# A change to a kernel

A Trainium2 kernel in Tile for eight cores. Each change is traced through the code before it is run; then its result is given, and at the end why.

## The inputs

From the reference program:

~~~python
D_MODEL = 1024
BATCH = 1
SEQ = 1024
DEPTH = 1
HEAD_DIM = 64
N_HEADS_DIL = 8
N_HEADS_SB = 8
D_DIL = N_HEADS_DIL * HEAD_DIM
D_SB = N_HEADS_SB * HEAD_DIM
D_MIX = D_DIL + D_SB
DILATION_PATTERNS = ((128, 1), (512, 4), (2048, 16))
SB_BLOCK = 128
N_GROUPS = 4
EXPERTS_PER_GROUP = 8
N_EXPERTS = N_GROUPS * EXPERTS_PER_GROUP
TOP_K = 2
D_FF_EXPERT = D_MODEL // 2
MOE_BLOCK = 128
NORM_EPS = 1e-6
kernel_name = "hymba_dilated_stickbreak_hmoe_block"
_drawn_inputs = setup_float32
def setup_float32(seed: int = 0) -> dict:
    key = jax.random.key(0)
    ks = jax.random.split(key, 16)
    d = D_MODEL
    def nrm(k, shape, std):
        return jax.random.normal(k, shape, jnp.float32) * std
    return {
        "x": nrm(ks[0], (BATCH, SEQ, d), 1.0),
        "c": nrm(ks[1], (BATCH, d), 1.0),
        "w_ada": nrm(ks[2], (DEPTH, d, 6 * d), 0.5 * d ** -0.5),
        "b_ada": nrm(ks[3], (DEPTH, 6 * d), 0.02),
        "g_mix": 1.0 + nrm(ks[4], (DEPTH, d), 0.02),
        "w_in": nrm(ks[5], (DEPTH, d, 3 * D_MIX), d ** -0.5),
        "g_dil_out": 1.0 + nrm(ks[6], (DEPTH, D_DIL), 0.02),
        "g_sb_out": 1.0 + nrm(ks[7], (DEPTH, D_SB), 0.02),
        "w_out": nrm(ks[8], (DEPTH, D_MIX, d), D_MIX ** -0.5),
        "g_ffn": 1.0 + nrm(ks[9], (DEPTH, d), 0.02),
        "w_group": nrm(ks[10], (DEPTH, d, N_GROUPS), d ** -0.5),
        "w_expert": nrm(ks[11], (DEPTH, d, N_EXPERTS), d ** -0.5),
        "w_gate": nrm(ks[12], (DEPTH, N_EXPERTS, d, D_FF_EXPERT), d ** -0.5),
        "w_up": nrm(ks[13], (DEPTH, N_EXPERTS, d, D_FF_EXPERT), d ** -0.5),
        "w_down": nrm(ks[14], (DEPTH, N_EXPERTS, D_FF_EXPERT, d), D_FF_EXPERT ** -0.5),
        "g_final": 1.0 + nrm(ks[15], (d,), 0.02),
    }
def setup_float32(seed=0):
    import zlib
    import numpy as np
    out = dict(_drawn_inputs(seed))
    spreads = {}
    factors = {'g_mix': 6.093, 'g_dil_out': 8.0, 'g_sb_out': 8.0, 'g_ffn': 6.319, 'g_final': 2.863}
    for name, (base, spread) in spreads.items():
        noise = np.random.default_rng([zlib.crc32(name.encode()), seed]).standard_normal(out[name].shape)
        drawn = base * np.exp(spread * noise) if base else spread * noise
        out[name] = __import__('jax').numpy.asarray(drawn.astype(out[name].dtype))
    for name, factor in factors.items():
        out[name] = (out[name] * factor).astype(out[name].dtype)
    return out
def setup_inputs():
    return {k: jnp.asarray(v).astype(jnp.bfloat16) for k, v in setup_float32(0).items()}
~~~

## The kernel

This version passes the check below. Parts that the changes do not touch are left out, as marked.

~~~python
import math
import ml_dtypes
import numpy as np
import concourse.bass as bass
from concourse import mybir
DT = mybir.dt
F32, F32R, BF16, FP16, I32 = DT.float32, DT.float32r, DT.bfloat16, DT.float16, DT.int32
ACTF = mybir.ActivationFunctionType
ALU = mybir.AluOpType
AX = mybir.AxisListType
GROUPS = [list(range(8))]
EPS = 1e-6
CAP = 128
CORES = ("core_a", "core_b", "hbm")
def input_shard_spec():
    return {
        "w_ada": (None, None, CORES),
        "b_ada": (None, CORES),
        "w_gate": (None, CORES, None, None),
        "w_up": (None, CORES, None, None),
        "w_down": (None, CORES, None, None),
    }
def _log_scale():
    best = None
    for k in range(1024, 2048):
        a = np.float16(k / 1024.0)
        b2, b3 = np.float16(math.log(2) / float(a)), np.float16(math.log(3) / float(a))
        err = max(abs(float(a) * float(b2) / math.log(2) - 1), abs(float(a) * float(b3) / math.log(3) - 1))
        if best is None or err < best[0]:
            best = (err, a, b2, b3)
    return best[1:]
# ... lines 32 to 35 left out
    count = ((dist >= 0) & (dist <= 128)).astype(int)
# ... lines 37 to 42 left out
    ident = np.eye(128)
# ... lines 44 to 64 left out
def kernel(tc, ins, outs):
# ... lines 66 to 73 left out
    pid = nc.sync.partition_id()
    h_dram = nc.dram_tensor("h_all", [1024, 1024], BF16)
    y_dram = nc.dram_tensor("y_all", [1152, 1024], BF16)
    with tc.sbuf_pool(name="keep", bufs=1) as kp, tc.psum_pool(name="ps", bufs=1) as ps:
        pj = tc.alloc_tile_pool(name="pj", bufs=4, space=bass.MemoryType.PSUM)
        def wide(name="wide"):
            return pz.tile([128, 1024], F32, name=name, tag="wide")
        def bank(name, tag="acc", dt=F32):
            return ps.tile([128, 2048 // (4 if dt in (F32, F32R) else 2)], dt, name=name, tag=tag, bufs=2 if tag == "tp" else 1)
        def rsqrt(y, ms, t):
            nc.vector.tensor_scalar(t.bitcast(I32), ms.bitcast(I32), 1, None, op0=ALU.logical_shift_right)
            nc.vector.tensor_scalar(y.bitcast(I32), t.bitcast(I32), -1.0, 1597463007.0, op0=ALU.mult, op1=ALU.add)
            for _ in range(3):
                nc.vector.tensor_mul(t, y, y)
                nc.vector.scalar_tensor_tensor(t, t, -0.5, ms, op0=ALU.mult, op1=ALU.mult)
                nc.vector.scalar_tensor_tensor(y, t, 1.5, y, op0=ALU.add, op1=ALU.mult)
        def inv_rms(pool, name, ss, n, width):
            ms = pool.tile([128, width], F32, name=name + "_ms")
            t = pool.tile([128, width], F32, name=name + "_t")
            y = pool.tile([128, width], F32, name=name)
            nc.vector.tensor_scalar(ms[:], ss, 1.0 / n, EPS, op0=ALU.mult, op1=ALU.add)
            rsqrt(y[:], ms[:], t[:])
            return y
        def keep_warm(dst, n):
            for _ in range(n):
                nc.tensor.matmul(dst[:, 0:512], ident[:], w_out[:, 0, 0:512], start=True, stop=True)
        def load_expert(pool, e, after=None):
            wg = pool.tile([128, 8, 512], BF16, name=f"wg{e}")
            if after is not None:
                nc.gpsimd.tensor_copy(wg[0 : after.shape[0], 0, 0:1], after)
            wu = pool.tile([128, 8, 512], BF16, name=f"wu{e}")
            wd = pool.tile([128, 4, 1024], BF16, name=f"wd{e}")
            nc.sync.dma_start(out=wg[:], in_=ins["w_gate"][0, e].rearrange("(t p) f -> p t f", p=128))
            nc.sync.dma_start(out=wu[:], in_=ins["w_up"][0, e].rearrange("(t p) f -> p t f", p=128))
            nc.sync.dma_start(out=wd[:], in_=ins["w_down"][0, e].rearrange("(t p) f -> p t f", p=128))
            return wg, wu, wd
        ident = kp.tile([128, 128], BF16, name="ident")
        c16 = kp.tile([128, c16_np.shape[1]], BF16, name="c16")
        c32 = kp.tile([128, 129], F32, name="c32")
# ... lines 113 to 119 left out
        ones32 = kp.tile([128, 64], F32, name="ones32")
        nc.vector.memset(ones32[:], 1.0)
        ones16 = kp.tile([128, 128], BF16, name="ones16")
        nc.vector.memset(ones16[:], 1.0)
        ident_r = kp.tile([128, 128], F32R, name="ident_r")
        ones_r = kp.tile([64, 2], F32R, name="ones_r")
        nc.vector.tensor_copy(ones_r[:], ones32[0:64, 0:2])
        modT = kp.tile([128, 48], F32, name="modT")
        vT = kp.tile([128, 40], F32, name="vT")
        s_ffn = kp.tile([128, 8], F32, name="s_ffn")
        gate_mix = kp.tile([128, 1024], F32, name="gate_mix")
        gate_ffn = kp.tile([128, 1024], BF16, name="gate_ffn")
        x_own = kp.tile([128, 1024], BF16, name="x_own")
        xs1 = kp.tile([128, 1024], F32, name="xs1")
        w_out = kp.tile([128, 8, 1024], BF16, name="w_out")
        wr = kp.tile([128, 8, 36], BF16, name="wr")
        sel = kp.tile([32, 4], F32, name="sel")
        info = kp.tile([128, 8, 4, 5], BF16, name="info")
        sel16 = kp.tile([32, 4], BF16, name="sel16")
        gfin = kp.tile([128, 1024], BF16, name="gfin")
        wrs = kp.tile([128, 8, 36], F32, name="wrs")
        lb = kp.tile([128, 36], F32, name="lb")
        wta = kp.tile([32, 8, 2, 128], BF16, name="wta")
        qk = tc.alloc_tile_pool(name="qkv", bufs=1, reuse_waits="tile")
        o_mine = {h: qk.tile([64, 8, 128], F32, name=f"o_{h}") for h in "sd"}
        qa = {h: qk.tile([128, 1024], BF16, name=f"qa_{h}", tag=f"qa_{h}") for h in "sd"}
        ka = {h: qk.tile([128, 1024], BF16, name=f"ka_{h}", tag=f"ka_{h}") for h in "sd"}
        kb = {h: qk.tile([128, 1024], BF16, name=f"kb_{h}", tag=f"kb_{h}") for h in "sd"}
        qb = {"s": qa["s"], "d": qk.tile([128, 1024], BF16, name="qb_d")}
        vs = qk.tile([128, 8, 128], F32R, name="vs", tag="vs")
        vd = qk.tile([128, 8, 128], F32R, name="vd")
        vv = {"s": vs, "d": vd}
        oa_d = qk.tile([64, 8, 128], F32, name="oa_d")
        pr1 = tc.alloc_tile_pool(name="proj", bufs=1, side="right")
        s0 = tc.alloc_tile_pool(name="st0", bufs=1)
        if True:
            v4 = s0.tile([40, 128], BF16, name="v4")
            nc.vector.memset(v4[:], 0.0)
            wa = s0.tile([128, 8, 768], BF16, name="wa")
            wa_src = ins["w_ada"][0].rearrange("(t p) f -> p t f", p=128)
            row = lambda name, p: ins[name][0, :].rearrange("(t p) -> t p", p=p)
            xs = s0.tile([128, 8, 1024], BF16, name="xs")
            x_src = ins["x"][0].rearrange("(t p) d -> p t d", p=128)
            b6 = s0.tile([6, 128], BF16, name="b6")
            nc.sync.dma_start(out=v4[0:8, :], in_=row("c", 128))
            nc.scalar.dma_start(out=ident[:], in_=id_d[:, :])
            nc.sync.dma_start(out=b6[:], in_=row("b_ada", 128))
            nc.sync.dma_start(out=wa[:, 0:4, :], in_=wa_src[:, 0:4, :])
            nc.scalar.dma_start(out=wa[:, 4:8, :], in_=wa_src[:, 4:8, :])
            nc.sync.dma_start(out=c32[:], in_=c32_d[:, 0:129])
            shifts = s0.tile([128, 256], F32, name="shifts")
            step, carry = shifts[:, 0:128], shifts[:, 128:256]
            nc.sync.dma_start(out=v4[8:16, :], in_=row("g_mix", 128))
            nc.scalar.dma_start(out=xs[:, 0:4, :], in_=x_src[:, 0:4, :])
            w = s0.tile([128, 8, 6, 64], BF16, name="w")
            for j, off in enumerate((1536, 2048, 0, 512, 1024, 2560)):
                nc.sync.dma_start(out=w[:, :, j, :], in_=ins["w_in"][0, :, bass.ds(pid * 64 + off, 64)].rearrange("(t p) e -> p t e", p=128))
            nc.gpsimd.memset(qb["d"][64:128, :], 0.0)
            nc.gpsimd.memset(kb["d"][64:128, :], 0.0)
            nc.gpsimd.memset(qb["d"][64:96, :], 1.0)
            s1 = pr1
            xT = s1.tile([128, 8, 1024], BF16, name="xT")
            ss = s0.tile([128, 8], F32, name="ss")
            junk = s0.tile([128, 1024], BF16, name="junk")
            def turn(t):
                xp = bank("xp", "tp", BF16)
                for k in range(8):
                    nc.tensor.transpose(xp[:, 128 * k : 128 * k + 128], xs[:, t, 128 * k : 128 * k + 128], ident[:])
                nc.vector.tensor_copy(xT[:, :, 128 * t : 128 * t + 128], xp[:].rearrange("p (k q) -> p k q", k=8))
# ... lines 189 to 193 left out
            ce = s0.tile([128, 8], F32, name="ce")
# ... lines 195 to 197 left out
            chl = s0.tile([128, 8, 2], BF16, name="chl")
# ... lines 199 to 204 left out
            mine = s0.tile([128, 6], F32, name="mine")
            mview = mps[:, 0:12].rearrange("p (b k) -> p b k", k=2)
            msum = s0.tile([128, 6], F32, name="msum")
# ... lines 208 to 211 left out
            mrow = s0.tile([6, 128], F32, name="mrow")
            nc.vector.tensor_add(mrow[:], m6[0:6, 0:128], b6[:])
            mall = s0.tile([6, 8, 128], F32, name="mall")
            with tc.collective(replica_groups=GROUPS, shared_outs=[mall[:]], sems=1) as cc:
                (recv,) = cc.sems
                inc = cc.remote_dma_broadcast_einops(mall[:], mrow[:], remote_sem=recv, repeat="R p f -> S p R f")
                cc.wait_inc(recv, inc, acquire=[mall[:]])
            nc.gpsimd.tensor_copy(xs[0:6, 4, 0:1], mrow[:, 0:1])
            nc.sync.dma_start(out=xs[:, 4:8, :], in_=x_src[:, 4:8, :])
# ... lines 221 to 240 left out
            tok = s0.tile([128, 8, 4, 3], BF16, name="tok")
            nc.sync.dma_start(out=tok[:], in_=tok_d[:, :, :, :])
            nc.sync.dma_start(out=gfin[:], in_=ins["g_final"][:].unsqueeze(0).to_broadcast([128, 1024]))
            mtp = bank("mtp", "op")
            for r in range(8):
                nc.tensor.transpose(mtp[:, 6 * r : 6 * r + 6], mall[:, r, :], ident32[0:6, 0:6])
            nc.vector.tensor_copy(modT[:], mtp[:, 0:48])
            s_mix = s0.tile([128, 8], F32, name="s_mix")
            nc.vector.scalar_tensor_tensor(s_mix[:], modT[:, 8:16], 1.0, vT[:, 8:16], op0=ALU.add, op1=ALU.mult)
            wh = s1.tile([128, 8, 384], BF16, name="wh")
            wl = s1.tile([128, 8, 384], BF16, name="wl")
            wflat = w[:].rearrange("p t j e -> p t (j e)")
            shl = s0.tile([128, 8, 2], BF16, name="shl")
            nc.vector.tensor_copy(shl[:, :, 0], modT[:, 0:8])
            nc.vector.tensor_sub(shl[:, :, 1], modT[:, 0:8], shl[:, :, 0])
            rbc = s1.tile([128, 1024], F32, name="rbc")
            bqk = s1.tile([128, 2], F32, name="bqk")
            bv = s1.tile([128, 128], F32, name="bv")
            rstd = s1.tile([128, 8], F32, name="rstd")
            half = s0.tile([128, 1], F32, name="half")
            nc.gpsimd.memset(half[:], 1.0)
            nc.gpsimd.memset(half[0:64, :], 0.125)
        def norms(hf):
            tt = slice(4 * hf, 4 * hf + 4)
            ms = s0.tile([128, 4], F32, name="ms", tag="ms", bufs=2)
            t = s0.tile([128, 4], F32, name="mt", tag="mt", bufs=2)
            y = rstd[:, tt]
            nc.vector.tensor_scalar(ms[:], ss[:, tt], 1.0 / 1024, EPS, op0=ALU.mult, op1=ALU.add)
            yield nc.vector.tensor_scalar(t[:].bitcast(I32), ms[:].bitcast(I32), 1, None, op0=ALU.logical_shift_right)
            yield nc.vector.tensor_scalar(y.bitcast(I32), t[:].bitcast(I32), -1.0, 1597463007.0, op0=ALU.mult, op1=ALU.add)
            for _ in range(3):
                yield nc.vector.tensor_mul(t[:], y, y)
                yield nc.vector.scalar_tensor_tensor(t[:], t[:], -0.5, ms[:], op0=ALU.mult, op1=ALU.mult)
                yield nc.vector.scalar_tensor_tensor(y, t[:], 1.5, y, op0=ALU.add, op1=ALU.mult)
        def contract(g, hf, qp, only=None):
            for t in range(8) if only is None else (only,):
                for k, ww in enumerate((wh, wl)):
                    nc.tensor.matmul(qp, ww[:, t, 128 * g : 128 * g + 128], xT[:, t, 512 * hf : 512 * hf + 512], start=t == 0 and k == 0, stop=t == 7 and k == 1)
        def evict(g, h, hf, qp):
            sl = slice(512 * hf, 512 * hf + 512)
            f = pr1.tile([128, 512], F32, name="qkf", tag="qkf", bufs=2)
            nc.vector.tensor_mul(f[:], qp, rbc[:, sl])
            lo, hi = slice(0, 64), slice(64, 128)
            b = bqk[:, g : g + 1]
            nc.scalar.activation(qa[h][lo, sl], f[lo, :], ACTF.Identity, bias=b[lo])
            nc.scalar.activation(ka[h][hi, sl], f[hi, :], ACTF.Identity, bias=b[hi])
            nc.vector.scalar_tensor_tensor(qa[h][hi, sl], f[lo, :], b[lo], qa[h][lo, sl], op0=ALU.add, op1=ALU.subtract)
            if h == "s":
                nc.vector.scalar_tensor_tensor(kb[h][hi, sl], f[hi, :], b[hi], ka[h][hi, sl], op0=ALU.add, op1=ALU.subtract)
                nc.vector.tensor_copy(kb[h][lo, sl], kb[h][hi, sl])
                nc.vector.tensor_copy(ka[h][lo, sl], ka[h][hi, sl])
            else:
                nc.vector.scalar_tensor_tensor(kb[h][lo, sl], f[hi, :], b[hi], ka[h][hi, sl], op0=ALU.add, op1=ALU.subtract)
                nc.gpsimd.tensor_copy(qb[h][lo, sl], qa[h][lo, sl])
                nc.gpsimd.tensor_copy(ka[h][lo, sl], ka[h][hi, sl])
        vlast = qk.tile([64, 8], F32, name="vlast")
        def contract_v(hf, vp):
            for t in range(4):
                tok_t = slice(512 * hf + 128 * t, 512 * hf + 128 * t + 128)
                for k in range(8):
                    nc.tensor.matmul(vp[:, 128 * t : 128 * t + 128], xT[:, k, tok_t], wh[:, k, 256:384], start=k == 0, stop=False)
                    nc.tensor.matmul(vp[:, 128 * t : 128 * t + 128], xT[:, k, tok_t], wl[:, k, 256:384], start=False, stop=k == 7)
        def finish_v(hf, vp):
            tt = slice(4 * hf, 4 * hf + 4)
            for t in range(4 * hf, 4 * hf + 4):
                nc.vector.scalar_tensor_tensor(vf[:, t, :], vp[:, 128 * (t % 4) : 128 * (t % 4) + 128], rstd[:, t : t + 1], bv[:], op0=ALU.mult, op1=ALU.add)
            nc.scalar.copy(vd[:, tt, 64:128], vf[:, tt, 0:64])
            nc.gpsimd.tensor_sub(vd[:, tt, 0:64], vf[:, tt, 0:64], vd[:, tt, 64:128].bitcast(F32))
        def steps(hf):
            tt = slice(4 * hf, 4 * hf + 4)
            dv = bank("dv")
            nc.tensor.matmul(dv[:, 0:256], step, vf[:, tt, 64:128], start=True, stop=False)
            first = 0 if hf else 1
            nc.tensor.matmul(dv[:, 64 * first : 256], carry, vf[:, 4 * hf + first - 1 : 4 * hf + 3, 64:128], start=False, stop=True)
            dvv = dv[:, 0:256].rearrange("p (t e) -> p t e", t=4)
            nc.scalar.copy(vs[:, tt, 64:128], dvv)
            nc.vector.tensor_sub(vs[:, tt, 0:64], dvv, vs[:, tt, 64:128].bitcast(F32))
        def ends():
            vl = bank("vl", "op")
            for t in range(8):
                nc.tensor.matmul(vl[0:64, t : t + 1], vf[:, t, 64:128], ident32[:, 127:128], start=True, stop=True)
            nc.vector.tensor_copy(vlast[:], vl[0:64, 0:8])
        def spread_a(hf):
            rtp = bank("rtp", "op")
            nc.tensor.transpose(rtp[0:4, 0:128], rstd[:, 4 * hf : 4 * hf + 4], ident32)
            rrow = s0.tile([4, 128], F32, name="rrow", tag="rrow", bufs=2)
            nc.vector.tensor_copy(rrow[:], rtp[0:4, 0:128])
            return rrow
        def spread_b(hf, rrow):
            rb = bank("rb")
            for t in range(4):
                nc.tensor.matmul(rb[:, 128 * t : 128 * t + 128], ident32[0:4, t : t + 1].to_broadcast([4, 128]), rrow[:], start=True, stop=True)
            nc.vector.tensor_scalar(rbc[:, 512 * hf : 512 * hf + 512], rb[:], half[:], None, op0=ALU.mult)
        def bias_qk():
            bps = bank("bps", "op")
            for g in range(2):
                for t in range(8):
                    nc.tensor.matmul(bps[:, 2 * g : 2 * g + 2], wflat[:, t, 128 * g : 128 * g + 128], shl[:, t, :], start=t == 0, stop=t == 7)
            bsum = s0.tile([128, 2], F32, name="bsum")
            bview = bps[:, 0:4].rearrange("p (g k) -> p g k", k=2)
            nc.vector.tensor_copy(bsum[:], bview[:, :, 0])
            nc.vector.tensor_add(bqk[:], bview[:, :, 1], bsum[:])
            nc.vector.tensor_scalar(bqk[:], bqk[:], half[:], None, op0=ALU.mult)
        def bias_v():
            bvp = bank("bvp", "op")
            for t in range(8):
                for k in range(2):
                    nc.tensor.matmul(bvp[:, 0:128], shl[:, t, k : k + 1].to_broadcast([128, 128]), wflat[:, t, 256:384], start=t == 0 and k == 0, stop=t == 7 and k == 1)
            nc.scalar.copy(bv[:], bvp[:, 0:128])
        one = lambda name: pj.tile([128, 512], F32, name=name, tag="one", bufs=4)
        q00, q10 = one("q00"), one("q10")
        bias_qk()
        first = norms(0)
        for t in range(8):
            nc.scalar.activation(wh[:, t, :], wflat[:, t, :], ACTF.Copy, scale=s_mix[:, t : t + 1])
            nc.vector.scalar_tensor_tensor(wl[:, t, :], wflat[:, t, :], s_mix[:, t : t + 1], wh[:, t, :], op0=ALU.mult, op1=ALU.subtract)
            if t >= 2:
# ... lines 358 to 361 left out
        for _ in first:
# ... lines 363 to 376 left out
        for _ in second:
            pass
        evict(1, "d", 0, q10[:])
        q01, q11 = one("q01"), one("q11")
        contract(0, 1, q01[:])
        rrow1 = spread_a(1)
        vf = pr1.tile([128, 8, 128], F32, name="vf")
        finish_v(0, vp0)
        contract(1, 1, q11[:])
        spread_b(1, rrow1)
        evict(0, "s", 1, q01[:])
        vp1 = one("vp1")
        contract_v(1, vp1)
        evict(1, "d", 1, q11[:])
        steps(0)
        finish_v(1, vp1)
        steps(1)
        ends()
        nc.gpsimd.tensor_copy(info[:, :, :, 0:3], tok[:])
        nc.gpsimd.tensor_copy(sel16[:], sel[:])
        vps2 = bank("vps2", "acc", BF16)
        nc.tensor.transpose(vps2[:, 0:40], v4[:], ident[0:40, 0:40])
        nc.vector.tensor_copy(vT[:, 16:40], vps2[:, 16:40])
        s0.release()
        manual.__exit__(None, None, None)
        pj.release()
        pz = tc.alloc_tile_pool(name="pz", bufs=2, space=bass.MemoryType.PSUM)
        at = tc.alloc_tile_pool(name="att", bufs=1, reuse_waits="tile")
        zero16 = at.tile([128, 1024], BF16, name="zero16", tag="otmp", bufs=2)
        nc.gpsimd.memset(zero16[:], 0.0)
        nc.sync.dma_start(out=y_dram[:, :].rearrange("(t p) d -> p t d", p=128), in_=zero16[:].unsqueeze(1).to_broadcast([128, 9, 1024]))
        den = at.tile([128, 8], F32, name="den_d")
        state = {}
        def scores(head, i):
            n = 128 * (i + 1)
            z = wide("z")
            q = slice(128 * i, 128 * i + 128)
            for a in range(0, n, 512):
                b = min(a + 512, n)
                last = b == n
                nc.tensor.matmul(z[:, a:b], qa[head][:, q], ka[head][:, a:b], start=True, stop=False)
                nc.tensor.matmul(z[:, a:b], qb[head][:, q], kb[head][:, a:b], start=False, stop=head == "s" and not last)
                if head == "d":
                    m0 = 128 * (7 - i)
                    nc.tensor.matmul(z[:, a:b], ident_a, mask[:, m0 + a : m0 + b], start=False, stop=True)
                elif last:
                    nc.tensor.matmul(z[:, n - 128 : n], ident_a, sbmask, start=False, stop=True)
            state["z", head, i] = z
        def peak(i):
            nm = at.tile([128, 1], F32, name="nm", tag="nm", bufs=4)
            nc.vector.tensor_reduce(nm[:], state["z", "d", i][:, 0 : 128 * (i + 1)], AX.X, ALU.max, negate=True)
            state["m", i] = nm
        def soften(i):
            n = 128 * (i + 1)
            z = state.pop(("z", "d", i))
            wt = at.tile([128, 1024], F32R, name="wt", tag="wt", bufs=3)
            nm = state.pop(("m", i))
            nc.scalar.activation(wt[:, 0:n], z[:, 0:n], ACTF.Exp, bias=nm[:], accum_out=den[:, i : i + 1])
            state["w", "d", i] = wt
        def remain(i):
            n = 128 * (i + 1)
            z = state.pop(("z", "s", i))
            kpt = at.tile([128, 1024], F32, name="kpt", tag="kpt", bufs=2)
            nc.scalar.activation(kpt[:, 0:n], z[:, 0:n], ACTF.Tanh, scale=-0.5)
            nc.gpsimd.tensor_scalar(kpt[:, 0:n], kpt[:, 0:n], 0.5, 0.5, op0=ALU.mult, op1=ALU.add)
            state["k", i] = kpt
        def sticks(i):
            n = 128 * (i + 1)
            kpt = state.pop(("k", i))
            wt = at.tile([128, 1024], F32R, name="wt", tag="wt", bufs=3)
            nc.vector.tensor_tensor_scan(wt[:, 0:n][:, ::-1], kpt[:, 0:n][:, ::-1], kpt[:, 0:n][:, ::-1], 1.0, ALU.mult, ALU.min)
            state["w", "s", i] = wt
        def flip(head, i):
            wt = state.pop(("w", head, i))
            pT = at.tile([128, 8, 128], F32R, name="pT", tag="pT", bufs=3)
# ... lines 452 to 462 left out
        def values(head, i, grp):
# ... lines 464 to 475 left out
            tmp = at.tile([64, 512], F32, name="otmp", tag="otmp", bufs=2)
# ... lines 477 to 483 left out
            else:
# ... lines 485 to 487 left out
                nc.vector.tensor_add(dst, op[0:64, 0:n], tmp[:, 0:n])
        def exchange(dst, src):
            with tc.collective(replica_groups=GROUPS, shared_outs=[dst], sems=1) as cc:
                (recv,) = cc.sems
                inc = cc.remote_dma_broadcast_einops(dst, src, remote_sem=recv, rearrange="R p S f -> S p R f")
                cc.wait_inc(recv, inc, acquire=[dst])
        def mix_operands(oa, sq, og, oh, ol, g0):
            nc.scalar.activation(sq[:], oa[:], ACTF.Square)
            gain = lambda o: vT[0:64, g0 + o : g0 + 8 : 2].unsqueeze(2).to_broadcast([64, 4, 128])
            nc.vector.tensor_mul(og[0:64], oa[:, 0:8:2, :], gain(0))
            nc.vector.tensor_mul(og[64:128], oa[:, 1:8:2, :], gain(1))
            nc.scalar.copy(oh[:], og[:])
            nc.vector.tensor_sub(ol[:], og[:], oh[:])
        def mix_scale(name, pool, sq, tag):
            sp = bank("sp", tag)
            for r in range(8):
                nc.tensor.matmul(sp[:, 0:2], sq[:, r, :], ones_r[:], start=r == 0, stop=r == 7)
            return inv_rms(pool, name, sp[:, 0:1], 512, 1)
        def project_out(dst, oh, ol, j0, sl):
            for k, oo in enumerate((oh, ol)):
                for j in range(4):
                    nc.tensor.matmul(dst, oo[:, j, :], w_out[:, j0 + j, sl], start=k == 0 and j == 0, stop=k == 1 and j == 3)
        def gate_rows():
            ghl = at.tile([128, 3, 8, 2], BF16, name="ghl")
            for g, c0 in enumerate((16, 40, 24)):
                nc.vector.tensor_copy(ghl[:, g, :, 0], modT[:, c0 : c0 + 8])
                nc.vector.tensor_sub(ghl[:, g, :, 1], modT[:, c0 : c0 + 8], ghl[:, g, :, 0])
            for g, dst in enumerate((gate_mix, gate_ffn)):
                for hf in range(2):
                    gp = bank("gp")
                    for t in range(4):
                        for k in range(2):
                            nc.tensor.matmul(gp[:, 128 * t : 128 * t + 128], ghl[:, g, 4 * hf + t, k : k + 1].to_broadcast([128, 128]), ident[:], start=k == 0, stop=k == 1)
                    nc.scalar.copy(dst[:, 512 * hf : 512 * hf + 512], gp[:])
            nc.vector.scalar_tensor_tensor(s_ffn[:], modT[:, 32:40], 1.0, vT[:, 16:24], op0=ALU.add, op1=ALU.mult)
            nc.vector.tensor_mul(wrs[:], wr[:], s_ffn[:].unsqueeze(2).to_broadcast([128, 8, 36]))
            lbp = bank("lbp")
            for t in range(8):
                for k in range(2):
                    nc.tensor.matmul(lbp[:, 0:36], ghl[:, 2, t, k : k + 1].to_broadcast([128, 128]), wr[:, t, :], start=t == 0 and k == 0, stop=t == 7 and k == 1)
            nc.vector.tensor_copy(lb[:], lbp[:, 0:36])
        def after_s():
            oa_s = qk.tile([64, 8, 128], F32, name="oa_s", tag="vs")
            exchange(oa_s[:], o_mine["s"][:])
            state["oa_s"] = oa_s
        def stickbreak_half():
            sq_s = at.tile([64, 8, 128], F32R, name="sq_s", tag="kpt", bufs=2)
            og_s = qk.tile([128, 4, 128], F32, name="og_s", tag="qa_s")
            oh_s = qk.tile([128, 4, 128], BF16, name="oh_s", tag="ka_s")
            ol_s = qk.tile([128, 4, 128], BF16, name="ol_s", tag="kb_s")
# ... lines 538 to 545 left out
        def prefetch():
            ex = tc.alloc_tile_pool(name="ex", bufs=1, side="right", reuse_waits="tile")
            for e in (2, 3):
                experts.append(load_expert(ex, e))
            return ex
        gate_rows()
        groups = {"s": ([0, 1, 2, 3], [4, 5, 6, 7]), "d": ([7, 6, 5, 4], [3, 2], [1, 0])}
# ... lines 553 to 562 left out
        for c in range(8 + lead + 1):
# ... lines 564 to 572 left out
            if s_at(c) is not None:
# ... lines 574 to 590 left out
        mo = tc.alloc_tile_pool(name="cst", bufs=1, reuse_waits="tile")
        sq_d = mo.tile([64, 8, 128], F32R, name="sq_d")
        og_d = mo.tile([128, 4, 128], F32, name="og_d")
        oh_d = mo.tile([128, 4, 128], BF16, name="oh_d")
        ol_d = mo.tile([128, 4, 128], BF16, name="ol_d")
        mix_operands(oa_d, sq_d, og_d, oh_d, ol_d, 24)
        x1 = xs1
        xt = mo.tile([128, 512], F32, name="xt", bufs=2)
        ss2 = mo.tile([128, 2], F32, name="ss2")
        junk2 = mo.tile([128, 512], F32, name="junk2", bufs=2)
        x1T = mo.tile([128, 8, 128], F32, name="x1T")
        yp1 = wide("yp1")
        for hf in range(2):
# ... lines 604 to 614 left out
        ss2s = mo.tile([128, 1], F32, name="ss2s")
# ... lines 616 to 620 left out
        lg = mo.tile([128, 36], F32, name="lg")
        nc.vector.scalar_tensor_tensor(lg[:], lp[:, 0:36], r2[:], lb[:], op0=ALU.mult, op1=ALU.add)
        gm = mo.tile([128, 1], F32, name="gm")
        nc.vector.tensor_reduce(gm[:], lg[:, 0:4], AX.X, ALU.max)
        ge = mo.tile([128, 4], F32, name="ge")
        gs = mo.tile([128, 1], F32, name="gs")
        ngm = mo.tile([128, 1], F32, name="ngm")
        nc.vector.tensor_scalar(ngm[:], gm[:], -1.0, None, op0=ALU.mult)
        nc.scalar.activation(ge[:], lg[:, 0:4], ACTF.Exp, bias=ngm[:], accum_out=gs[:])
        pen = mo.tile([128, 4], F32, name="pen")
        nc.vector.tensor_scalar(pen[:], lg[:, 0:4], gm[:], -1e30, op0=ALU.is_lt, op1=ALU.mult)
        le = mo.tile([128, 32], F32, name="le")
        nc.vector.tensor_tensor(le[:].rearrange("p (g e) -> p g e", g=4), lg[:, 4:36].rearrange("p (g e) -> p g e", g=4), pen[:].unsqueeze(2).to_broadcast([128, 4, 8]), ALU.add)
        top = mo.tile([128, 8], F32, name="top")
        nc.vector.max(top[:], le[:])
        nm1 = mo.tile([128, 1], F32, name="nm1")
        nc.vector.tensor_scalar(nm1[:], top[:, 0:1], -1.0, None, op0=ALU.mult)
        e2 = mo.tile([128, 1], F32, name="e2")
        nc.scalar.activation(e2[:], top[:, 1:2], ACTF.Exp, bias=nm1[:])
        ee = mo.tile([128, 32], F32, name="ee")
        nc.scalar.activation(ee[:], le[:], ACTF.Exp, bias=nm1[:])
        den = mo.tile([128, 1], F32, name="den")
        nc.vector.scalar_tensor_tensor(den[:], e2[:], 1.0, gs[:], op0=ALU.add, op1=ALU.mult)
        nc.vector.reciprocal(den[:], den[:])
        wt32 = mo.tile([128, 32], F32, name="wt32")
# ... lines 646 to 649 left out
        wtm = mo.tile([32, 2, 128], BF16, name="wtm")
        nc.vector.tensor_copy(wtm[:, 0, :], wtp[0:32, 0:128])
        nc.vector.tensor_sub(wtm[:, 1, :], wtp[0:32, 0:128], wtm[:, 0, :])
        warm = mo.tile([1, 1], F32, name="warm")
        nc.scalar.activation(warm[:], wt32[0:1, 0:1], ACTF.Silu)
        with tc.collective(replica_groups=GROUPS, shared_outs=[wta[:]], sems=1) as cc:
            (recv,) = cc.sems
            inc = cc.remote_dma_broadcast_einops(wta[:].rearrange("p r k f -> p r (k f)"), wtm[:].rearrange("p k f -> p (k f)"), remote_sem=recv, repeat="R p f -> S p R f")
            cc.wait_inc(recv, inc, acquire=[wta[:]])
        xn = mo.tile([128, 1024], BF16, name="xn")
        nc.vector.tensor_copy(xn[0:32, 0:1], wtm[:, 1, 0:1])
        nc.vector.tensor_scalar(xn[:], x1[:], r2[:], None, op0=ALU.mult)
        with tc.collective(replica_groups=GROUPS, shared_outs=[h_dram[:, :]], sems=1) as cc:
            (recv,) = cc.sems
            inc = cc.remote_dma_broadcast_einops(h_dram[:, :], xn[:], remote_sem=recv, repeat="R p f -> S (R p) f")
            cc.wait_inc(recv, inc, acquire=[h_dram[:, :]])
        mo.release()
        qk.release()
        mo = tc.alloc_tile_pool(name="moe", bufs=1, reuse_waits="tile")
# ... lines 669 to 675 left out
        mk16 = mo.tile([128, 8, 4], BF16, name="mk16")
        nc.vector.tensor_scalar(mk16[:], wv[:, :, 0, :], 0.0, None, op0=ALU.is_gt)
        off = mo.tile([128, 8, 4], F32, name="off")
# ... lines 679 to 686 left out
        pos = mo.tile([128, 8, 4], F32, name="pos")
        posf = pos[:].rearrange("p c e -> p (c e)")
        posb = mo.tile([128, 8, 4], BF16, name="posb")
        nc.vector.tensor_sub(posb[:].rearrange("p c e -> p (c e)"), pp[:, 0:32], off[:].rearrange("p c e -> p (c e)"))
        def run_round(pool, most):
            for e in range(4):
                ph = pool.tile([128, 8, 128], BF16, name="ph", tag="ph", bufs=min(most, 2))
                nc.vector.tensor_tensor(ph[:], slots.unsqueeze(1).to_broadcast([128, 8, 128]), posb[:, :, e].unsqueeze(2).to_broadcast([128, 8, 128]), ALU.is_equal)
                ip = bank("ip", "op")
                for c in range(8):
                    nc.tensor.matmul(ip[:, 0:5], ph[:, c, :], info[:, c, e, :], start=c == 0, stop=c == 7)
                src_row = pool.tile([128, 1], I32, name="src_row", tag="src_row", bufs=min(most, 4))
                iraw = pool.tile([128, 5], F32, name="iraw", tag="iraw", bufs=min(most, 4))
                nc.vector.tensor_copy(iraw[:], ip[:, 0:5])
                nc.vector.scalar_tensor_tensor(src_row[:], iraw[:, 1:2], 128.0, iraw[:, 0:1], op0=ALU.mult, op1=ALU.add)
                row = pool.tile([128, 1], F32, name="row", tag="row", bufs=min(most, 4))
                nc.vector.scalar_tensor_tensor(row[:], iraw[:, 1:2], 128.0, iraw[:, 0:1], op0=ALU.mult, op1=ALU.add)
                pad = pool.tile([128, 1], F32, name="pad", tag="pad", bufs=min(most, 4))
                nc.vector.scalar_tensor_tensor(pad[:], iraw[:, 2:3], spare, spare, op0=ALU.mult, op1=ALU.subtract)
                dst_row = pool.tile([128, 1], I32, name="dst_row", tag="dst_row", bufs=min(most, 4))
                nc.vector.tensor_sub(dst_row[:], row[:], pad[:])
                wslot = pool.tile([128, 1], F32, name="wslot", tag="wslot", bufs=min(most, 4))
                nc.vector.tensor_add(wslot[:], iraw[:, 3:4], iraw[:, 4:5])
                yield e, src_row, dst_row, wslot
        def block(pool, most, e, src_row, dst_row, wslot):
            if True:
                xg = pool.tile([128, 1024], BF16, name="xg", tag="xg", bufs=min(most, 4))
                nc.gpsimd.indirect_dma_start(out=xg[:], out_offset=None, in_=h_dram[:, :], in_offset=bass.IndirectOffsetOnAxis(ap=src_row[:], axis=0))
                xgp = bank("xgp", "tp", BF16)
                for k in range(8):
                    nc.tensor.transpose(xgp[:, 128 * k : 128 * k + 128], xg[:, 128 * k : 128 * k + 128], ident[:])
                xgT = pool.tile([128, 8, 128], BF16, name="xgT", tag="xgT", bufs=min(most, 2))
                for k in range(8):
                    src = xgp[:, 128 * k : 128 * k + 128]
                    if k % 2:
                        nc.scalar.activation(xgT[:, k, :], src, ACTF.Identity, scale=s_ffn[:, k : k + 1], bias=modT[:, 24 + k : 25 + k])
                    else:
                        nc.vector.tensor_scalar(xgT[:, k, :], src, s_ffn[:, k : k + 1], modT[:, 24 + k : 25 + k], op0=ALU.mult, op1=ALU.add)
                wg, wu, wd = experts[e]
                gu = wide("gu")
                for m, ww in enumerate((wg, wu)):
                    for f in range(4):
                        o = 512 * m + 128 * f
                        for k in range(8):
                            nc.tensor.matmul(gu[:, o : o + 128], ww[:, k, 128 * f : 128 * f + 128], xgT[:, k, :], start=k == 0, stop=k == 7)
                sg = pool.tile([128, 512], F32, name="sg", tag="sg", bufs=min(most, 2))
                nc.scalar.activation(sg[:], gu[:, 0:512], ACTF.Silu)
                hT = pool.tile([128, 4, 128], BF16, name="hT", tag="hT", bufs=min(most, 2))
                nc.vector.tensor_mul(hT[:].rearrange("p f s -> p (f s)"), gu[:, 512:1024], sg[:])
                y = pool.tile([128, 1024], BF16, name="y", tag="y", bufs=min(most, 2))
                for hf in range(2):
                    sl = slice(512 * hf, 512 * hf + 512)
                    yw = bank("yw", "acc")
                    for f in range(4):
                        nc.tensor.matmul(yw[:], hT[:, f, :], wd[:, f, sl], start=f == 0, stop=f == 3)
                    if hf:
                        nc.scalar.activation(y[:, sl], yw[:], ACTF.Copy, scale=wslot[:])
                    else:
                        nc.vector.tensor_scalar(y[:, sl], yw[:], wslot[:], None, op0=ALU.mult)
                nc.gpsimd.indirect_dma_start(out=y_dram[:, :], out_offset=bass.IndirectOffsetOnAxis(ap=dst_row[:], axis=0), in_=y[:], in_offset=None, compute_op=ALU.add)
        for n, slot in enumerate(list(run_round(mo, 4))):
            if n == 0:
                manual.__exit__(None, None, None)
            block(mo, 4, *slot)
        nc.vector.tensor_sub(posf, pp[:, 0:32], off[:].rearrange("p c e -> p (c e)"))
        cmax = mo.tile([128, 1], F32, name="cmax")
# ... lines 753 to 755 left out
        extra = kp.tile([1, 1], I32, name="extra")
        nc.vector.tensor_copy(extra[:], cmax[0:1, :])
        n_extra = nc.values_load(extra[0:1, 0:1], min_val=0, max_val=1024 // CAP)
        with tc.If(n_extra > 0):
            with tc.For_i(0, n_extra, 1):
                nc.vector.tensor_scalar(posf, posf, -float(CAP), None, op0=ALU.add)
                nc.vector.tensor_copy(posb[:], pos[:])
                with tc.sbuf_pool(name="again", bufs=1) as again:
                    for slot in run_round(again, 1):
                        block(again, 1, *slot)
        yall = mo.tile([128, 8, 1024], BF16, name="yall", tag="big")
        with tc.collective(replica_groups=GROUPS, shared_outs=[yall[:]], shared_ins=[y_dram[:, :]], sems=1) as cc:
            (recv,) = cc.sems
            inc = cc.remote_dma_broadcast_einops(yall[:], y_dram[0:1024, :].rearrange("(s p) f -> p s f", p=128), remote_sem=recv, rearrange="R p S f -> S p R f")
            cc.wait_inc(recv, inc, acquire=[yall[:]], acquire_for_writing=[y_dram[:, :]])
        x2 = mo.tile([128, 1024], F32, name="x2")
        ss3 = mo.tile([128, 2], F32, name="ss3")
        sq3 = mo.tile([128, 512], BF16, name="sq3")
        for hf in range(2):
            sl = slice(512 * hf, 512 * hf + 512)
            for n in (4, 2, 1):
                nc.vector.tensor_add(yall[:, 0:n, sl], yall[:, 0:n, sl], yall[:, n : 2 * n, sl])
            nc.vector.tensor_mul(x2[:, sl], yall[:, 0, sl], gate_ffn[:, sl])
            nc.vector.tensor_add(x2[:, sl], x2[:, sl], x1[:, sl])
            nc.scalar.activation(sq3[:], x2[:, sl], ACTF.Square, accum_out=ss3[:, hf : hf + 1])
        ss3s = mo.tile([128, 1], F32, name="ss3s")
        nc.vector.tensor_add(ss3s[:], ss3[:, 0:1], ss3[:, 1:2])
        r3 = inv_rms(mo, "r3", ss3s[:], 1024, 1)
        fin = mo.tile([128, 1024], BF16, name="fin")
        nc.vector.scalar_tensor_tensor(fin[:], x2[:], r3[:], gfin[:], op0=ALU.mult, op1=ALU.mult)
        every = mo.tile([128, 8, 1024], BF16, name="every", tag="big")
        with tc.collective(replica_groups=GROUPS, shared_outs=[every[:]], sems=1) as cc:
            (recv,) = cc.sems
            inc = cc.remote_dma_broadcast_einops(every[:], fin[:], remote_sem=recv, repeat="R p f -> S p R f")
            cc.wait_inc(recv, inc, acquire=[every[:]])
        for j in range(4):
            (nc.sync if j % 2 else nc.scalar).dma_start(out=outs[0][0].rearrange("(r p) f -> p r f", p=128)[:, 2 * j : 2 * j + 2, :], in_=every[:, 2 * j : 2 * j + 2, :])
# ... lines 793 to 796 left out
~~~

## The check

Each version is built for the chip and then run in the instruction-level simulator with its race detector on. The run must end, and the outputs must be finite and agree with the reference within bounds. A version can fail by a data race, a semaphore race, a deadlock, NaN or inf, wrong values, a read of memory that it has not written, or a refusal by the build. The simulator fills memory that was never written with NaN and refuses most reads of bytes that still belong to an earlier tile. Tile gives a tile its slot at its first write; tiles of one tag take their slots in the order in which the code first writes them, while other ready work may be reordered; a deadlock over slots is found when the kernel is built.

## Change 1, to the kernel above

~~~diff
--- before.py
+++ after.py
@@ -3,6 +3,8 @@
 import numpy as np
 import concourse.bass as bass
 from concourse import mybir
+from concourse.libnrt import CoreAddress, get_dma_mask_from_physical
+from concourse.replica_groups import logical_to_physical_core_id
 DT = mybir.dt
 F32, F32R, BF16, FP16, I32 = DT.float32, DT.float32r, DT.bfloat16, DT.float16, DT.int32
 ACTF = mybir.ActivationFunctionType
@@ -94,9 +96,9 @@
             nc.vector.tensor_scalar(ms[:], ss, 1.0 / n, EPS, op0=ALU.mult, op1=ALU.add)
             rsqrt(y[:], ms[:], t[:])
             return y
-        def keep_warm(dst, n):
+        def keep_warm(dst, src, n):
             for _ in range(n):
-                nc.tensor.matmul(dst[:, 0:512], ident[:], w_out[:, 0, 0:512], start=True, stop=True)
+                nc.tensor.matmul(dst[:, 0:512], ident[:], src, start=True, stop=True)
         def load_expert(pool, e, after=None):
             wg = pool.tile([128, 8, 512], BF16, name=f"wg{e}")
             if after is not None:
@@ -163,14 +165,14 @@
             b6 = s0.tile([6, 128], BF16, name="b6")
             nc.sync.dma_start(out=v4[0:8, :], in_=row("c", 128))
             nc.scalar.dma_start(out=ident[:], in_=id_d[:, :])
+            nc.sync.dma_start(out=wa[:, 0:4, :], in_=wa_src[:, 0:4, :])
             nc.sync.dma_start(out=b6[:], in_=row("b_ada", 128))
-            nc.sync.dma_start(out=wa[:, 0:4, :], in_=wa_src[:, 0:4, :])
             nc.scalar.dma_start(out=wa[:, 4:8, :], in_=wa_src[:, 4:8, :])
             nc.sync.dma_start(out=c32[:], in_=c32_d[:, 0:129])
             shifts = s0.tile([128, 256], F32, name="shifts")
             step, carry = shifts[:, 0:128], shifts[:, 128:256]
             nc.sync.dma_start(out=v4[8:16, :], in_=row("g_mix", 128))
-            nc.scalar.dma_start(out=xs[:, 0:4, :], in_=x_src[:, 0:4, :])
+            nc.sync.dma_start(out=xs[:, 0:4, :], in_=x_src[:, 0:4, :])
             w = s0.tile([128, 8, 6, 64], BF16, name="w")
             for j, off in enumerate((1536, 2048, 0, 512, 1024, 2560)):
                 nc.sync.dma_start(out=w[:, :, j, :], in_=ins["w_in"][0, :, bass.ds(pid * 64 + off, 64)].rearrange("(t p) e -> p t e", p=128))
@@ -241,6 +243,9 @@
             tok = s0.tile([128, 8, 4, 3], BF16, name="tok")
             nc.sync.dma_start(out=tok[:], in_=tok_d[:, :, :, :])
             nc.sync.dma_start(out=gfin[:], in_=ins["g_final"][:].unsqueeze(0).to_broadcast([128, 1024]))
+            one = lambda name: pj.tile([128, 512], F32, name=name, tag="one", bufs=4)
+            q00, q10 = one("q00"), one("q10")
+            keep_warm(q00, xs[:, 0, 0:512], 3)
             mtp = bank("mtp", "op")
             for r in range(8):
                 nc.tensor.transpose(mtp[:, 6 * r : 6 * r + 6], mall[:, r, :], ident32[0:6, 0:6])
@@ -308,7 +313,7 @@
             nc.gpsimd.tensor_sub(vd[:, tt, 0:64], vf[:, tt, 0:64], vd[:, tt, 64:128].bitcast(F32))
         def steps(hf):
             tt = slice(4 * hf, 4 * hf + 4)
-            dv = bank("dv")
+            dv = bank("dv", "tp")
             nc.tensor.matmul(dv[:, 0:256], step, vf[:, tt, 64:128], start=True, stop=False)
             first = 0 if hf else 1
             nc.tensor.matmul(dv[:, 64 * first : 256], carry, vf[:, 4 * hf + first - 1 : 4 * hf + 3, 64:128], start=False, stop=True)
@@ -347,9 +352,9 @@
                 for k in range(2):
                     nc.tensor.matmul(bvp[:, 0:128], shl[:, t, k : k + 1].to_broadcast([128, 128]), wflat[:, t, 256:384], start=t == 0 and k == 0, stop=t == 7 and k == 1)
             nc.scalar.copy(bv[:], bvp[:, 0:128])
-        one = lambda name: pj.tile([128, 512], F32, name=name, tag="one", bufs=4)
-        q00, q10 = one("q00"), one("q10")
+        keep_warm(q00, xs[:, 0, 0:512], 4)
         bias_qk()
+        keep_warm(q00, xs[:, 0, 0:512], 3)
         first = norms(0)
         for t in range(8):
             nc.scalar.activation(wh[:, t, :], wflat[:, t, :], ACTF.Copy, scale=s_mix[:, t : t + 1])
@@ -382,16 +387,16 @@
         rrow1 = spread_a(1)
         vf = pr1.tile([128, 8, 128], F32, name="vf")
         finish_v(0, vp0)
-        contract(1, 1, q11[:])
-        spread_b(1, rrow1)
-        evict(0, "s", 1, q01[:])
         vp1 = one("vp1")
         contract_v(1, vp1)
-        evict(1, "d", 1, q11[:])
+        spread_b(1, rrow1)
+        finish_v(1, vp1)
+        evict(0, "s", 1, q01[:])
+        contract(1, 1, q11[:])
         steps(0)
-        finish_v(1, vp1)
         steps(1)
         ends()
+        evict(1, "d", 1, q11[:])
         nc.gpsimd.tensor_copy(info[:, :, :, 0:3], tok[:])
         nc.gpsimd.tensor_copy(sel16[:], sel[:])
         vps2 = bank("vps2", "acc", BF16)
@@ -514,14 +519,16 @@
                 nc.vector.tensor_sub(ghl[:, g, :, 1], modT[:, c0 : c0 + 8], ghl[:, g, :, 0])
             for g, dst in enumerate((gate_mix, gate_ffn)):
                 for hf in range(2):
-                    gp = bank("gp")
+                    gp = bank("gp", "op" if hf else "acc")
                     for t in range(4):
                         for k in range(2):
                             nc.tensor.matmul(gp[:, 128 * t : 128 * t + 128], ghl[:, g, 4 * hf + t, k : k + 1].to_broadcast([128, 128]), ident[:], start=k == 0, stop=k == 1)
                     nc.scalar.copy(dst[:, 512 * hf : 512 * hf + 512], gp[:])
+                    if hf:
+                        yield
             nc.vector.scalar_tensor_tensor(s_ffn[:], modT[:, 32:40], 1.0, vT[:, 16:24], op0=ALU.add, op1=ALU.mult)
             nc.vector.tensor_mul(wrs[:], wr[:], s_ffn[:].unsqueeze(2).to_broadcast([128, 8, 36]))
-            lbp = bank("lbp")
+            lbp = bank("lbp", "op")
             for t in range(8):
                 for k in range(2):
                     nc.tensor.matmul(lbp[:, 0:36], ghl[:, 2, t, k : k + 1].to_broadcast([128, 128]), wr[:, t, :], start=t == 0 and k == 0, stop=t == 7 and k == 1)
@@ -548,7 +555,7 @@
             for e in (2, 3):
                 experts.append(load_expert(ex, e))
             return ex
-        gate_rows()
+        gates = gate_rows()
         groups = {"s": ([0, 1, 2, 3], [4, 5, 6, 7]), "d": ([7, 6, 5, 4], [3, 2], [1, 0])}
         group = {(h, i): g for h in "sd" for g in groups[h] for i in g}
         lead = 1
@@ -570,6 +577,9 @@
             if s_at(c + 1) is not None:
                 scores("s", s_at(c + 1))
                 remain(s_at(c + 1))
+            if c < 2:
+                for _ in range(2 if c else 1):
+                    next(gates, None)
             if s_at(c) is not None:
                 sticks(s_at(c))
             if d_at(c - 1) is not None:
@@ -744,10 +754,16 @@
                     else:
                         nc.vector.tensor_scalar(y[:, sl], yw[:], wslot[:], None, op0=ALU.mult)
                 nc.gpsimd.indirect_dma_start(out=y_dram[:, :], out_offset=bass.IndirectOffsetOnAxis(ap=dst_row[:], axis=0), in_=y[:], in_offset=None, compute_op=ALU.add)
+                return y
         for n, slot in enumerate(list(run_round(mo, 4))):
             if n == 0:
                 manual.__exit__(None, None, None)
-            block(mo, 4, *slot)
+            y_last = block(mo, 4, *slot)
+        eps = mo.tile([128, 1], F32, name="eps")
+        nc.vector.memset(eps[:], EPS)
+        root = mo.tile([128, 1], F32, name="root")
+        nc.scalar.activation(root[0:1, :], y_last[0:1, 0:1], ACTF.Square)
+        nc.scalar.activation(root[0:1, :], root[0:1, :], ACTF.Sqrt)
         nc.vector.tensor_sub(posf, pp[:, 0:32], off[:].rearrange("p c e -> p (c e)"))
         cmax = mo.tile([128, 1], F32, name="cmax")
         nc.vector.tensor_reduce(cmax[:], pp[:, 64:68], AX.X, ALU.max)
@@ -763,33 +779,52 @@
                 with tc.sbuf_pool(name="again", bufs=1) as again:
                     for slot in run_round(again, 1):
                         block(again, 1, *slot)
-        yall = mo.tile([128, 8, 1024], BF16, name="yall", tag="big")
-        with tc.collective(replica_groups=GROUPS, shared_outs=[yall[:]], shared_ins=[y_dram[:, :]], sems=1) as cc:
-            (recv,) = cc.sems
-            inc = cc.remote_dma_broadcast_einops(yall[:], y_dram[0:1024, :].rearrange("(s p) f -> p s f", p=128), remote_sem=recv, rearrange="R p S f -> S p R f")
-            cc.wait_inc(recv, inc, acquire=[yall[:]], acquire_for_writing=[y_dram[:, :]])
+        halves = [mo.tile([128, 8, 512], BF16, name=f"yall{hf}") for hf in range(2)]
+        total = [bank("total0", "acc"), bank("total1", "op")]
+        keep_warm(total[0], x_own[:, 0:512], 24)
+        with tc.collective(replica_groups=GROUPS, shared_outs=[t[:] for t in halves], shared_ins=[y_dram[:, :]], sems=2) as cc:
+            incs = []
+            for hf, t in enumerate(halves):
+                src = y_dram[0:1024, 512 * hf : 512 * hf + 512].rearrange("(s p) f -> p s f", p=128)
+                incs.append(cc.remote_dma_broadcast_einops(t[:], src, remote_sem=cc.sems[hf], rearrange="R p S f -> S p R f"))
+            cc.wait_inc(cc.sems[0], incs[0], acquire=[halves[0][:]])
+            cc.wait_inc(cc.sems[1], incs[1], acquire=[halves[1][:]], acquire_for_writing=[y_dram[:, :]])
         x2 = mo.tile([128, 1024], F32, name="x2")
         ss3 = mo.tile([128, 2], F32, name="ss3")
         sq3 = mo.tile([128, 512], BF16, name="sq3")
         for hf in range(2):
             sl = slice(512 * hf, 512 * hf + 512)
-            for n in (4, 2, 1):
-                nc.vector.tensor_add(yall[:, 0:n, sl], yall[:, 0:n, sl], yall[:, n : 2 * n, sl])
-            nc.vector.tensor_mul(x2[:, sl], yall[:, 0, sl], gate_ffn[:, sl])
+            for r in range(8):
+                nc.tensor.matmul(total[hf][:], ident[:], halves[hf][:, r, :], start=r == 0, stop=r == 7)
+            nc.vector.tensor_mul(x2[:, sl], total[hf][:], gate_ffn[:, sl])
             nc.vector.tensor_add(x2[:, sl], x2[:, sl], x1[:, sl])
             nc.scalar.activation(sq3[:], x2[:, sl], ACTF.Square, accum_out=ss3[:, hf : hf + 1])
+            (nc.vector if hf else nc.gpsimd).tensor_mul(x2[:, sl], x2[:, sl], gfin[:, sl])
         ss3s = mo.tile([128, 1], F32, name="ss3s")
+        r3 = mo.tile([128, 1], F32, name="r3")
         nc.vector.tensor_add(ss3s[:], ss3[:, 0:1], ss3[:, 1:2])
-        r3 = inv_rms(mo, "r3", ss3s[:], 1024, 1)
+        nc.scalar.activation(root[:], ss3s[:], ACTF.Sqrt, scale=1.0 / 1024, bias=eps[:])
+        nc.vector.reciprocal(r3[:], root[:])
         fin = mo.tile([128, 1024], BF16, name="fin")
-        nc.vector.scalar_tensor_tensor(fin[:], x2[:], r3[:], gfin[:], op0=ALU.mult, op1=ALU.mult)
-        every = mo.tile([128, 8, 1024], BF16, name="every", tag="big")
+        nc.vector.tensor_scalar(fin[:, 0:512], x2[:, 0:512], r3[:], None, op0=ALU.mult)
+        nc.scalar.activation(fin[:, 512:1024], x2[:, 512:1024], ACTF.Copy, scale=r3[:])
+        every = mo.tile([128, 8, 1024], BF16, name="every")
+        rows = outs[0][0].rearrange("(r p) f -> p r f", p=128)
         with tc.collective(replica_groups=GROUPS, shared_outs=[every[:]], sems=1) as cc:
             (recv,) = cc.sems
-            inc = cc.remote_dma_broadcast_einops(every[:], fin[:], remote_sem=recv, repeat="R p f -> S p R f")
-            cc.wait_inc(recv, inc, acquire=[every[:]])
-        for j in range(4):
-            (nc.sync if j % 2 else nc.scalar).dma_start(out=outs[0][0].rearrange("(r p) f -> p r f", p=128)[:, 2 * j : 2 * j + 2, :], in_=every[:, 2 * j : 2 * j + 2, :])
+            for arm in tc.SwitchCoreId([mybir.EngineType.Pool, mybir.EngineType.SP], n=128):
+                rank = arm.logical % 8
+                phys = lambda r: logical_to_physical_core_id(arm.logical - rank + r, arm.node_id_4)
+                mask_to_0 = lambda r: get_dma_mask_from_physical(phys(r), phys(0))
+                if rank:
+                    to = CoreAddress.from_physical(phys(0))
+                    cc.remote_dma(every[:, rank, :], fin[:], remote_sem=recv, pid=to.pnc, routing_id=to.rid, dma_engine_mask=mask_to_0(rank))
+                else:
+                    nc.sync.dma_start(out=rows[:, 0, :], in_=fin[:])
+                    cc.wait_entry_barrier(synchronizes=[every[:]])
+                    cc.wait_inc(recv, sum(bin(mask_to_0(r)).count("1") for r in range(1, 8)), acquire=[every[:]])
+                    for r, n in ((1, 2), (3, 2), (5, 3)):
+                        nc.sync.dma_start(out=rows[:, r : r + n, :], in_=every[:, r : r + n, :])
         mo.release()
         ex.release()
         pz.release()
~~~

### Trace

1. The diff, in order.
- Imports add `CoreAddress`, `get_dma_mask_from_physical` and `logical_to_physical_core_id`.
- `keep_warm` gains `src`.
- The `b6` and `wa[:, 0:4]` loads swap on SP, and the `xs[:, 0:4]` load moves from ACT to SP.
- `one`, `q00` and `q10` are made before `mtp`. Warm matmuls of 3, 4 and 3 write `q00`, tag `one` (4 banks).
- `dv` moves from `acc` to `tp`.
- The second-half projections are reordered: `vp1`, `spread_b`, `finish_v(1)`, `evict(0)`, `contract(1,1,q11)`, steps, ends, `evict(1)`.
- `gate_rows` becomes a generator using `acc` and `op`, advanced at c = 0 and 1.
- `block` returns `y`. New tiles are `eps` and `root`, with an early Sqrt.
- `yall`, tag `big`, becomes two tiles of [128, 8, 512], with two semaphores. PSUM tiles `total0` (`acc`) and `total1` (`op`) are added, with 24 warm matmuls.
- The sum is done by identity matmuls, the norm by Sqrt and reciprocal, and `every` loses its tag.
- The last broadcast becomes a gather to rank 0, with a `SwitchCoreId`.

2. `keep_warm(q00, xs[:, 0, 0:512], 3)`. The operands are `ident` (bf16, 128x128) and 512 bf16 columns; the output is 512 fp32, exactly one bank. Who writes `xs[:, 0]`? `nc.sync.dma_start(out=xs[:, 0:4, :], ...)` does, earlier in program order, so Tile waits on that DMA. The gating copy writes `xs[0:6, 4, 0:1]`, which is other bytes. Each warm matmul has `start=True, stop=True`, and `contract` opens with `start=t == 0 and k == 0`, which overwrites. Warm results never reach a sum. `bias_qk` between them writes the `op` bank, not `q00`'s. No 2-argument call of `keep_warm` is printed; the left-out lines cannot be inspected for one.

3. Loads. The swapped DMAs write separate tiles (`b6`, `wa`, `xs`), and their readers follow in program order. The queue change removes no wait, since Tile waits on completion rather than on queue position.

4. Can tag `one` deadlock? First writes run `q00`, `q10`, `vp0` (first write unseen), `q01`, then `vp1`, `q11`. `vp1` is the fifth tile and `q11` the sixth. `evict(1, "d", 0, q10[:])` is printed before `q01`, and `finish_v(0, vp0)` before `contract_v(1, vp1)`, so two slots are free without needing anything later. `q01` is emptied before `q11` is written. No cycle forms.

5. Data order in the reordered block. `spread_b(1, rrow1)` fills `rbc[:, 512:1024]` before `evict(0, "s", 1, ...)` and `evict(1, "d", 1, ...)`, both of which multiply by it. `finish_v(1)` fills `vf[:, 4:8]`, reading `rstd[:, 4:8]`, finished by `for _ in second`. `steps(0)` uses `vf[:, 0:4]` with carry over `vf[:, 0:3]`. `steps(1)` uses `vf[:, 4:8]` and carry `vf[:, 3:7]`. `ends` reads all eight. All are written first.
The `dv` tile is fp32 [128, 512], 2 KiB, as is the bf16 [128, 1024] `tp` tile. With two `tp`, one `acc`, one `op` and four `one` banks the total is 8.

6. `gate_rows` by hand. At c = 0 one `next` does g = 0 with `acc` (hf 0) and `op` (hf 1), then yields. At c = 1 two calls do g = 1 to its yield, then `s_ffn`, `wrs`, `lbp`, and end; `None` absorbs the stop. All outputs are complete long before `mix_scale` and the router.
Could an open `values` group hold `op` or `acc` then? `pT` has 3 buffers against groups of 4, so a group may well keep its bank open across trips. The d work for `d_at(c - 1)` is printed after the gates; at c = 0 it is `d_at(-1)`, and at c = 1 the gates come before it in the trip. The s work printed in front of the gates, `scores` and `remain`, takes no `acc` or `op` bank, and `sticks(s_at(c))` comes after. The printed order leaves both banks free. Lines 564 to 572 and most of `values` are left out, so this holds for what is visible.

7. `root`. `y_last[0:1, 0:1]` is the last `y` of tag `y` (2 buffers), finite, and nothing later takes that slot because `again` is another pool. Square then Sqrt is non-negative. The later `root[:]` write covers all 128 rows before `reciprocal` reads them. The Trainium skill warns that a function missing from the active set gives silent garbage but that a compiler pass places the loads, so Silu inside the `If` after Sqrt costs only time.

8. Space. `yall` and `every` shared 16384 bytes; now 8192 + 8192 + 16384 = 32768, a growth of 16 KiB. Does it fit? Printed `kp` tiles from `ident` to `wta` total 39220 bytes, `c16` being unknown. Four experts take 4 x 24576 = 98304. The block tags take 4096 + 8192 + 4096 + 4096 + 2048 + 4096 = 26624. `x2`, `sq3` and `fin` take 7168. With the 32768 that is 204084, before `c16` and the small tiles.
The skill's usable figure is about 208 KiB = 212992, leaving about 8,700. `c16` holds at least the mask slice reaching column 1920, that is 3840 bytes or more if stored there, leaving about 5 KB for the small tiles.
Now `again` adds roughly 11.3 KB. If its bytes are only held inside its `with`, the later halves can reuse them; if added to the full `mo`, the total passes the limit. Which applies depends on the builder, and hidden tiles also count. This remains a real risk but cannot be settled.

9. Mid collective. The source is `y_dram[0:1024, 512*hf : 512*hf+512]` as "p s f" = [128, 8, 512]; the destination is [128, 8, 512]. The mapping is the old one with f halved. Each half has its own semaphore, `cc.sems[hf]`, with its own `incs[hf]`, so neither wait can be met by the other half's increments. `y_dram` is not written afterwards.

10. Sum. `total[hf]` gets 8 matmuls of identity by `halves[hf][:, r, :]`, with start at r = 0 and stop at r = 7. The 24 warm matmuls write `total0` from `x_own` and are overwritten at r = 0. fp32 accumulation replaces bf16 adds, so accuracy does not fall. `tensor_mul` takes one PSUM input. The GpSimd multiply of half 0 takes `x2` and `gfin`, both in SBUF; it follows the Square that reads `x2`, a tracked WAR. `root` = sqrt(ss/1024 + eps), and 1/root is the old `r3`. The skill measures Sqrt within 58 ULP on [1, 2), far under bf16. `fin` is written in both halves, on VectorE and ScalarE.

11. Final gather. Rank r of 1 to 7 writes `fin` to rank 0's `every[:, r, :]`. Rank 0 stores `rows[:, 0]` from `fin`, enters the barrier, waits for the sum of seven engine-mask popcounts, then stores rows 1-2, 3-4 and 5-7: seven blocks, none missing, none repeated. `every[:, 0]` is never read.
Is the count right? Senders pass `dma_engine_mask=mask_to_0(rank)` and rank 0 counts the same masks. The skill says each participating engine posts +1; what this call adds in total is not printed. Waiting for the full sum cannot pass while any block is short, provided each engine gives one.
Could a write arrive before `every` is ready? `every` no longer shares bytes with the halves by tag.
Ranks 1 to 7 no longer write `outs`. Whether every core's copy is compared is not in the printed lines.

12. Weighing. No certain fault appears. The riskiest new access is rank 0's read of `every[:, 1:8]`, closed by `cc.wait_inc(recv, sum(...), acquire=[every[:]])` over all seven senders. Open risks are the 16 KiB growth (a build refusal), then the gather's increment count and the outputs left unwritten on other ranks. The forecast is a pass, with space as the most likely failure.

Verdict before the run: it passes the check (chance of passing: 66 in 100).

### Result

The version was refused by the build.

~~~text
ValueError: Not enough space for pool "again" with 11.1875 kb per partition, max_allocated=0 in MemoryType.SB. There was 4.09375 kb per partition left
Pool allocated at kernel.py:860
~~~

## Trying a fix

Step 8 named this fault. Its 16 KiB growth, from untagging `every` beside `halves`, leaves 4.09375 KiB per partition. Pool `again`, with `mo` still full, needs 11.1875 KiB, so 7264 bytes are missing. Reusing dead `gate_mix` and `x_own` and dropping unused `every[:, 0]` frees 8192.

~~~diff
--- before.py
+++ after.py
@@ -790,5 +790,5 @@
             cc.wait_inc(cc.sems[0], incs[0], acquire=[halves[0][:]])
             cc.wait_inc(cc.sems[1], incs[1], acquire=[halves[1][:]], acquire_for_writing=[y_dram[:, :]])
-        x2 = mo.tile([128, 1024], F32, name="x2")
+        x2 = gate_mix
         ss3 = mo.tile([128, 2], F32, name="ss3")
         sq3 = mo.tile([128, 512], BF16, name="sq3")
@@ -806,8 +806,8 @@
         nc.scalar.activation(root[:], ss3s[:], ACTF.Sqrt, scale=1.0 / 1024, bias=eps[:])
         nc.vector.reciprocal(r3[:], root[:])
-        fin = mo.tile([128, 1024], BF16, name="fin")
+        fin = x_own
         nc.vector.tensor_scalar(fin[:, 0:512], x2[:, 0:512], r3[:], None, op0=ALU.mult)
         nc.scalar.activation(fin[:, 512:1024], x2[:, 512:1024], ACTF.Copy, scale=r3[:])
-        every = mo.tile([128, 8, 1024], BF16, name="every")
+        every = mo.tile([128, 7, 1024], BF16, name="every")
         rows = outs[0][0].rearrange("(r p) f -> p r f", p=128)
         with tc.collective(replica_groups=GROUPS, shared_outs=[every[:]], sems=1) as cc:
@@ -819,5 +819,5 @@
                 if rank:
                     to = CoreAddress.from_physical(phys(0))
-                    cc.remote_dma(every[:, rank, :], fin[:], remote_sem=recv, pid=to.pnc, routing_id=to.rid, dma_engine_mask=mask_to_0(rank))
+                    cc.remote_dma(every[:, rank - 1, :], fin[:], remote_sem=recv, pid=to.pnc, routing_id=to.rid, dma_engine_mask=mask_to_0(rank))
                 else:
                     nc.sync.dma_start(out=rows[:, 0, :], in_=fin[:])
@@ -825,5 +825,5 @@
                     cc.wait_inc(recv, sum(bin(mask_to_0(r)).count("1") for r in range(1, 8)), acquire=[every[:]])
                     for r, n in ((1, 2), (3, 2), (5, 3)):
-                        nc.sync.dma_start(out=rows[:, r : r + n, :], in_=every[:, r : r + n, :])
+                        nc.sync.dma_start(out=rows[:, r : r + n, :], in_=every[:, r - 1 : r - 1 + n, :])
         mo.release()
         ex.release()
~~~

`x2` gives back 4096 bytes, `fin` 2048 and the seventh-block `every` 2048: 8192 against 7264 needed, leaving 928. The reused tiles have matching shapes and dtypes, and Tile orders their new writes after old reads. No new remote buffer shares bytes. The final gather, its count and the switch arms have not run yet, and a second fault there is the main risk. Chance of passing: 77 in 100.

The patched version passed the check.

The run confirms that the freed space suffices and that the gather passes; it does not test the three savings singly, and the patched version was not run on a chip. It cures the fault and keeps the change; `fin` now waits for the warm reads of `x_own`. "No new remote buffer shares bytes" holds only for destinations: `fin` is a send's source. "Dead" `gate_mix` guesses at left-out lines. Sharing bytes between `halves` and `every` might save space as well; no run shown tries it with the new gather.

## Why change 1 failed

The deciding rule is read from the message and the code: an open pool's region counts all its tiles, including those first written after a temporary pool closes. Before the change the shared `tag="big"` kept that region small: the mid collective's buffer and the last one's took the same 16384 bytes, and 20576 bytes were left where 11456 were wanted.

On a chip. The build refuses this version, so no program exists and nothing reaches a chip.

The trace in hindsight. Step 8 went wrong. It formed a useful sum, named `again` as the danger, and then left it open: "If its bytes are only held inside its `with`, the later halves can reuse them". That was unchecked. `halves` and `every` are made by `mo.tile`, and `mo` is still open at `with tc.sbuf_pool(name="again", bufs=1)`.

The trace's own figures settled it: 204084 + 11456 = 215540 exceeds 212992 before `c16` is counted. With the old shared 16 KiB the same sum is 199156.

The same step's `c16` bound is also false. `m0 + n` is 128 * (7 - i) + 128 * (i + 1) = 1024 for every `i`, so the mask slice reaches column 1024, not 1920.

Step 11 has rank 0 wait at `wait_inc`. That call holds no engine; this core's later reads and writes of `every` wait for the count.

The gather's count by engine masks and the rows written by rank 0 alone stand in the patched version too.

To carry over. When a change drops a shared tag from a pool that is still open where a temporary pool is allocated, add the whole open pool, its later tiles included, to the temporary pool's bytes and compare the total with the space that the other open pools leave.
